# A change to a kernel

A Trainium2 kernel in Tile. Each change is traced through the code before it is run; then its result is given, and at the end why.

## The inputs

From the reference program:

~~~python
D_MODEL = 1024
BATCH = 1
SEQ = 512
DEPTH = 1
CONV_WIDTH = D_MODEL // 2
CONV_KERNEL = 31
N_HEADS = 8
HEAD_DIM = 64
ATT_WIDTH = N_HEADS * HEAD_DIM
N_BRANCH = 2
D_FF = -(-8 * D_MODEL // (3 * 256)) * 256
IN_COLS = 2 * CONV_WIDTH + 3 * ATT_WIDTH + N_BRANCH * D_MODEL
Q_BLOCK = 128
EPS = 1e-6
FOX_HEADS = 8
FOX_WIDTH = FOX_HEADS * HEAD_DIM
DIFF_HEADS = 4
DIFF_QK_DIM = 64
DIFF_V_DIM = 2 * DIFF_QK_DIM
DIFF_WIDTH = DIFF_HEADS * DIFF_V_DIM
MIX_WIDTH = FOX_WIDTH + DIFF_WIDTH
D_FF_2 = ((8 * D_MODEL + 767) // 768) * 256
BLOCK_Q = 128
NEG_INF = -1e30
SPLIT_SIZES = (
    FOX_WIDTH,
    FOX_WIDTH,
    FOX_WIDTH,
    FOX_HEADS,
    2 * DIFF_HEADS * DIFF_QK_DIM,
    2 * DIFF_HEADS * DIFF_QK_DIM,
    DIFF_WIDTH,
)
IN_WIDTH = sum(SPLIT_SIZES)
_drawn_inputs = setup_inputs
def setup_inputs(seed=0):
    out = dict(first_inputs(seed))
    for name, value in second_inputs(seed + 1).items():
        if name != "x":
            out[name + "_2"] = value
    return out
def setup_inputs(seed=0):
    import zlib
    import numpy as np
    out = dict(_drawn_inputs(seed))
    spreads = {}
    factors = {'pre_mix_g': 4.247,
     'post_mix_g': 4.002,
     'pre_ffn_g': 4.256,
     'post_ffn_g': 5.415,
     'conv_b': 4.513,
     'conv_ln_g': 7.31,
     'conv_ln_b': 7.859,
     'mix_norm_g_2': 4.346,
     'lambda_q1_2': 200.0,
     'lambda_k1_2': 4.554,
     'lambda_q2_2': 84.72,
     'lambda_k2_2': 23.272,
     'diff_norm_g_2': 24.225,
     'ffn_norm_g_2': 5.349,
     'final_norm_g_2': 23.182}
    for name, (base, spread) in spreads.items():
        noise = np.random.default_rng([zlib.crc32(name.encode()), seed]).standard_normal(out[name].shape)
        drawn = base * np.exp(spread * noise) if base else spread * noise
        out[name] = __import__('jax').numpy.asarray(drawn.astype(out[name].dtype))
    for name, factor in factors.items():
        out[name] = (out[name] * factor).astype(out[name].dtype)
    return out
~~~

## The kernel

This version passes the check below.

~~~python
from contextlib import ExitStack
import numpy as np
import concourse.bass as bass
import concourse.tile as tile
from concourse import mybir
from concourse.act_sets import SETS
F32 = mybir.dt.float32
FR = mybir.dt.float32r
BF = mybir.dt.bfloat16
AF = mybir.ActivationFunctionType
ALU = mybir.AluOpType
AX = mybir.AxisListType
D, S, H, HD = 1024, 512, 8, 64
P, HALF = 128, 256
KC = D // P
FC = 2816 // P
TAPS = 31
EPS = 1e-6
NEG = -1e30
FLT_MAX = 3.4028234e38
SET_ID = {s.name: i for i, s in enumerate(SETS)}
ACT_SET = {
    AF.Exp: SET_ID["natural_log_exp_and_others"],
    AF.Ln: SET_ID["natural_log_exp_and_others"],
    AF.Sigmoid: SET_ID["sigmoid_and_others"],
    AF.Silu: SET_ID["silu_and_others"],
}
VEC = {}
def _vec_layout():
    o = 0
    for name, n in [
        ("ada_b", 48), ("pre_mix_g", 8), ("post_mix_g", 8), ("pre_ffn_g", 8), ("post_ffn_g", 8),
        ("conv_b", 4), ("conv_ln_g", 4), ("conv_ln_b", 4), ("conv_w", 4 * TAPS),
        ("mix_norm_g_2", 8), ("ffn_norm_g_2", 8), ("final_norm_g_2", 8), ("diff_norm_g_2", 1), ("b_forget_2", 1),
    ]:
        VEC[name] = o
        o += n
    return o
NVEC = _vec_layout()
CONST = {}
def _const_layout():
    o = 0
    for name, n in [
        ("ident", 128), ("negtri", 128), ("mask_strict", 128), ("mask_causal", 128),
        ("alibi_l", 512), ("alibi_r", 2048), ("rows", 4), ("heads", 8), ("triones", 512),
    ]:
        CONST[name] = (o, n)
        o += n
    return o
NCONST = _const_layout()
def shape_constants():
    c = np.zeros((P, NCONST), np.float32)
    def put(name, a):
        o, n = CONST[name]
        c[: a.shape[0], o:o + n] = a
    i = np.arange(P)
    put("ident", np.eye(P, dtype=np.float32))
    put("negtri", np.where(i[:, None] >= i[None, :], -1.0, 0.0))
    put("mask_strict", np.where(i[:, None] < i[None, :], 0.0, NEG))
    put("mask_causal", np.where(i[None, :] <= i[:, None], 0.0, NEG))
    t = np.arange(S)
    put("alibi_l", np.stack([t, np.ones(S)]))
    r = np.zeros((2, 4, S))
    for h in range(4):
        slope = 2.0 ** (-2.0 * (h + 1))
        r[0, h] = -slope
        r[1, h] = slope * t
    put("alibi_r", r.reshape(2, 4 * S))
    put("rows", np.tile(np.eye(4), (8, 1)))
    put("heads", np.repeat(np.eye(8), 4, axis=0))
    put("triones", np.concatenate([(i[:, None] <= i[None, :]).astype(np.float32), np.ones((P, S - P))], 1))
    return c
RAW = 4
BUFS = {"w": 12, "h": 16, "o": 16, "s": 12, "c": 34, "g": 2}
BANKS = {"z": 3, "t": 2, "a": 1, "p": 2}
ALL_BANKS = "zzzttapp"
class Kernel:
    def __init__(self, tc, ctx, a):
        self.tc, self.nc, self.a = tc, tc.nc, a
        self.const = ctx.enter_context(tc.tile_pool(name="const", bufs=1))
        self.rawp = ctx.enter_context(tc.tile_pool(name="raw", bufs=RAW))
        self.slots = ctx.enter_context(tc.tile_pool(name="slots", bufs=1))
        self.small = ctx.enter_context(tc.tile_pool(name="small", bufs=16))
        self.psum = ctx.enter_context(tc.tile_pool(name="psum", bufs=1, space=bass.MemoryType.PSUM))
        self.set = self.load = None
        self.in_set = []
        self.n = 0
    def slot(self, tag="s", w=S, dtype=F32, name="s"):
        self.n += 1
        return self.slots.tile([P, w], dtype, name=f"{name}{self.n}", tag=tag, bufs=BUFS[tag], padded_shape=[P, S])
    def pair(self, tag, w=S, name="p"):
        return self.slot(tag, w, FR, name + "h"), self.slot(tag, w, FR, name + "l")
    def bank(self, tag="p", name="b"):
        self.n += 1
        return self.psum.tile([P, S], F32, name=f"{name}{self.n}", tag=tag, bufs=BANKS[tag])
    def tiny(self, name="t"):
        self.n += 1
        return self.small.tile([P, 4], F32, name=f"{name}{self.n}", tag="t")
    def col(self, name, n=KC):
        return self.const.tile([P, n], F32, name=name)
    def act(self, out, in_, func, **kw):
        want = ACT_SET.get(func)
        if want is None:
            return self.nc.scalar.activation(out=out, in_=in_, func=func, **kw)
        if want != self.set:
            load = self.nc.scalar.add_instruction(mybir.InstLoadActFuncSet(
                name=self.nc.get_next_instruction_name(), engine=mybir.EngineType.Activation, ins=[], outs=[],
                act_func_set_id=want))
            for name in self.in_set:
                self.after(load, name)
            self.set, self.load, self.in_set = want, load, [load.ins.name]
        ins = self.nc.scalar.activation(out=out, in_=in_, func=func, **kw)
        self.after(ins, self.load.ins.name)
        self.in_set.append(ins.ins.name)
        return ins
    def after(self, ins, name):
        self.tc.add_manual_dep(ins.ins, name, mybir.DependencyInfo(
            mybir.DependencyClass.NoSync, mybir.DependencyReason.DATA), reason="order of activation tables")
    def stt(self, out, in0, scalar, in1, op0, op1, eng=None):
        (eng or self.nc.vector).scalar_tensor_tensor(out=out, in0=in0, scalar=scalar, in1=in1, op0=op0, op1=op1)
    def mm(self, out, lhsT, rhs, start=False, stop=False):
        self.nc.tensor.matmul(out, lhsT=lhsT, rhs=rhs, start=start, stop=stop, skip_group_check=True)
    def mm3(self, out, a, b, start=False, stop=False):
        self.mm(out, a[0], b[0], start=start)
        self.mm(out, a[0], b[1])
        self.mm(out, a[1], b[0], stop=stop)
    def split(self, hi, lo, src, eng=None):
        self.nc.scalar.copy(out=hi, in_=src)
        (eng or self.nc.vector).tensor_sub(out=lo, in0=src, in1=hi.bitcast(F32))
    def stream(self, items):
        self.items = items
        self.raw, self.units = {}, {}
        self.next_dma = self.next_item = self.got = self.made = 0
    def prefetch(self):
        while self.next_dma < len(self.items) and self.next_dma < self.next_item + RAW:
            i = self.next_dma
            ap = self.items[i][1]
            t = self.rawp.tile([P, ap.shape[-1]], F32, name=f"raw{i}", tag="raw", padded_shape=[P, 1024])
            self.nc.sync.dma_start(out=t, in_=ap)
            self.raw[i] = t
            self.next_dma += 1
    def ready(self, n):
        while self.made < n and self.next_item < len(self.items):
            self.prefetch()
            i = self.next_item
            t = self.raw.pop(i)
            tag, _, f = self.items[i]
            if f is None:
                tiles = []
                for o in range(0, t.shape[-1], S):
                    w = min(S, t.shape[-1] - o)
                    hl = self.pair(tag, w, "w")
                    self.split(hl[0], hl[1], t[:, o:o + w], self.nc.gpsimd if self.made < KC else None)
                    tiles.append(hl)
                self.units[self.made] = tiles
                self.made += 1
            else:
                f(t)
            self.next_item += 1
            self.prefetch()
    def get(self, ahead=0):
        i = self.got
        self.got += 1
        self.ready(i + 1 + ahead)
        return self.units.pop(i)
    @staticmethod
    def blk(unit, c, w=P):
        hi, lo = unit[c * w // S]
        o = c * w % S
        return hi[:, o:o + w], lo[:, o:o + w]
    def rs(self, ss, n, width, tag="s"):
        r = self.slot(tag, width, name="r")
        self.act(r, ss, AF.Ln, scale=1.0 / n, bias=self.eps)
        self.act(r, r, AF.Exp, scale=-0.5)
        return r
    def colsum(self, acc, w, bank="t"):
        hi, lo = self.pair("s", w, "sum")
        self.nc.vector.tensor_copy(out=hi, in_=acc)
        self.nc.vector.tensor_sub(out=lo, in0=acc, in1=hi.bitcast(F32))
        ps = self.bank(bank, "ss")
        self.mm(ps[:, :w], self.ones, hi, start=True)
        self.mm(ps[:, :w], self.ones, lo, stop=True)
        return ps[:, :w]
    def sumsq(self, srcs, w=S):
        acc = None
        for src in srcs:
            sq = self.slot(name="sq")
            if isinstance(src, tuple):
                n = w // len(src)
                for e, part in enumerate(src):
                    self.act(sq[:, e * n:(e + 1) * n], part, AF.Square)
            else:
                self.act(sq[:, :w], src, AF.Square)
            if acc is None:
                acc = sq
            else:
                self.nc.vector.tensor_add(out=acc[:, :w], in0=acc[:, :w], in1=sq[:, :w])
        return acc
    def chain(self, half, y, gp, gs, sh, h, out=None):
        nc, x = self.nc, self.x
        sl = slice(half * HALF, half * HALF + HALF)
        part = lambda t, o: t[o // 2][:, o % 2 * HALF:o % 2 * HALF + HALF]
        if gp is not None:
            y0 = self.slot(name="y0")
            nc.scalar.copy(out=y0, in_=y[0])
            src = [y0] + y[1:]
            acc = self.sumsq(src)
            nc.vector.tensor_add(out=acc[:, :HALF], in0=acc[:, :HALF], in1=acc[:, HALF:])
            r = self.rs(self.colsum(acc[:, :HALF], HALF, "zt"[half]), D, HALF)
            for o in range(KC):
                t = self.slot(w=HALF, name="t")
                self.stt(t, part(src, o), gp[:, o:o + 1], r, ALU.mult, ALU.mult)
                nc.gpsimd.tensor_add(out=x[o][:, sl], in0=x[o][:, sl], in1=t)
        else:
            for o in range(KC):
                nc.vector.tensor_add(out=x[o][:, sl], in0=x[o][:, sl], in1=part(y, o))
        acc = self.sumsq([(x[2 * b][:, sl], x[2 * b + 1][:, sl]) for b in range(4)])
        nc.vector.tensor_add(out=acc[:, :HALF], in0=acc[:, :HALF], in1=acc[:, HALF:])
        r = self.rs(self.colsum(acc[:, :HALF], HALF, "zt"[half]), D, HALF)
        for o in range(KC):
            t = self.slot(w=HALF, name="t")
            self.stt(t, x[o][:, sl], gs[:, o:o + 1], r, ALU.mult, ALU.mult)
            if out is not None:
                nc.sync.dma_start(out=out[o][:, sl], in_=t)
                continue
            hh, hl = h[o][0][:, sl], h[o][1][:, sl]
            if sh is not None:
                self.act(hh, t, AF.Identity, bias=sh[:, o:o + 1])
                self.stt(hl, t, sh[:, o:o + 1], hh.bitcast(F32), ALU.add, ALU.subtract)
            else:
                self.split(hh, hl, t)
    def tile_product(self, h, tag="p"):
        u = self.get()
        ps = self.bank(tag, "pp")
        for c in range(KC):
            self.mm3(ps, self.blk(u, c), h[c], start=c == 0, stop=c == KC - 1)
        return ps
    def half_products(self, units, ps, h, half):
        sl = slice(half * HALF, half * HALF + HALF)
        for j, u in enumerate(units):
            for c in range(KC):
                self.mm3(ps[:, j * HALF:j * HALF + HALF], self.blk(u, c), (h[c][0][:, sl], h[c][1][:, sl]),
                         start=c == 0 and j == 0, stop=c == KC - 1 and j == 1)
    def token_product(self, h):
        ps = [self.bank(t, "tv") for t in "zzzt"]
        for c in range(KC):
            if c % 2 == 0:
                u = self.get()
            for b in range(4):
                ts = slice(b * P, b * P + P)
                self.mm3(ps[b], (h[c][0][:, ts], h[c][1][:, ts]), u[c % 2], start=c == 0, stop=c == KC - 1)
        return ps
    def stacked(self, ps):
        out = []
        for b in range(4):
            two = []
            for e in range(2):
                t = self.slot("c", dtype=FR, name="v")
                v = t.rearrange("p (h e d) -> p h e d", e=2, d=HD)
                src = ps[b][:, e * HALF:e * HALF + HALF].rearrange("p (h d) -> p h d", d=HD)
                self.split(v[:, :, 0, :], v[:, :, 1, :], src)
                two.append(t)
            out.append(two)
        return out
    def residual_product(self, nk, xs, last, args):
        tags = list(ALL_BANKS)
        ya = [self.bank(t, "ya") for t in tags[:4]]
        yb = None
        held = {}
        def half(y, k, hf):
            sl = slice(hf * HALF, hf * HALF + HALF)
            for o in range(KC):
                self.mm3(y[o // 2][:, o % 2 * HALF:o % 2 * HALF + HALF], self.blk(held[k], o),
                         (xs[k][0][:, sl], xs[k][1][:, sl]), start=k == 0 and o % 2 == 0, stop=k == nk - 1 and o % 2 == 1)
        def second(k):
            nonlocal yb
            if yb is None:
                yb = [self.bank(t, "yb") for t in tags[4:]]
            half(yb, k, 1)
            held[k] = xs[k] = None
        for k in range(nk):
            held[k] = self.get()
            half(ya, k, 0)
            if k < nk - last:
                second(k)
        self.chain(0, ya, *args)
        for k in range(nk - last, nk):
            second(k)
        return lambda: self.chain(1, yb, *args)
    def ffn_evac(self, g, gate, up, sl):
        s = self.slot(w=sl.stop - sl.start, name="sg")
        self.act(s, gate, AF.Silu)
        self.nc.vector.tensor_mul(out=s, in0=s, in1=up)
        self.split(g[0][:, sl], g[1][:, sl], s)
    def ffn(self, h, norms):
        first = 4
        new_g = lambda j: self.pair("o" if j < 8 else "c", name="g")
        units = [[self.get(), self.get()] for _ in range(first)]
        g = []
        for hf, tags in enumerate(("zzzt", "tapz")):
            if hf:
                norms()
            sl = slice(hf * HALF, hf * HALF + HALF)
            ps = [self.bank(t, "fh") for t in tags]
            for j in range(first):
                self.half_products(units[j], ps[j], h, hf)
            todo = [(j, ps[j], sl) for j in range(first)] if not hf else todo + [(j, ps[j], sl) for j in range(first)]
        g = [new_g(j) for j in range(first)]
        for j, b, sl in todo:
            self.ffn_evac(g[j], b[:, :HALF], b[:, HALF:], sl)
        ps = todo = None
        units = None
        for j in range(first, FC):
            gate, up = self.tile_product(h, "p"), self.tile_product(h, "z")
            g.append(new_g(j))
            self.ffn_evac(g[j], gate, up, slice(0, S))
        return g
    def kconst(self, name, dtype=None):
        o, n = CONST[name]
        t = self.const.tile([P, n], F32, name="f_" + name) if dtype is None else self.slot(w=n, name="f_" + name)
        self.nc.scalar.dma_start(out=t, in_=self.a["consts"][:, o:o + n])
        if dtype is None:
            return t
        r = self.const.tile([P, n], dtype, name="k_" + name)
        self.nc.vector.tensor_copy(out=r, in_=t)
        return r
    def query_key(self, h, qd, kd, p):
        qd[p], kd[p] = self.pair("c", name="q"), self.pair("c", name="k")
        self.query_key_evac(self.tile_product(h), self.tile_product(h), qd[p], kd[p], slice(0, S))
    def query_key_evac(self, q_ps, k_ps, q, k, sl):
        self.act(q[0][:, sl], q_ps, AF.Copy, scale=0.125)
        self.stt(q[1][:, sl], q_ps, 0.125, q[0][:, sl].bitcast(F32), ALU.mult, ALU.subtract)
        self.split(k[0][:, sl], k[1][:, sl], k_ps)
    def run(self):
        nc, a = self.nc, self.a
        vec = self.const.tile([P, NVEC], F32, name="vec")
        V = self.V = lambda name, i=0, n=1: vec[:, VEC[name] + i:VEC[name] + i + n]
        mods = self.col("mods", 48)
        self.eps = self.col("eps", 1)
        nc.vector.memset(self.eps, EPS)
        x = self.x = [self.slot("c", name="x") for _ in range(KC)]
        for c in range(KC):
            nc.sync.dma_start(out=x[c], in_=a["x_t"][c])
        cb = [self.slot("c", name="cb") for _ in range(2)]
        for e in range(2):
            nc.scalar.dma_start(out=cb[e], in_=a["c"][:, e * S:e * S + S].to_broadcast([P, S]))
        nc.scalar.dma_start(out=vec, in_=a["vec"])
        fill = self.slot(w=P, name="fill")
        self.ones = self.const.tile([P, P], FR, name="ones")
        self.negones = self.const.tile([P, P], FR, name="negones")
        nc.vector.memset(fill, 1.0)
        nc.vector.tensor_copy(out=self.ones, in_=fill)
        nc.vector.tensor_scalar(out=self.negones, in0=fill, scalar1=-1.0, scalar2=None, op0=ALU.mult)
        def ada(j):
            def f(t):
                for e in range(2):
                    nc.vector.tensor_tensor_reduce(
                        out=t[:, e * S:e * S + S], in0=t[:, e * S:e * S + S], in1=cb[e], scale=1.0,
                        scalar=mods[:, j:j + 1] if e else V("ada_b", j), op0=ALU.mult, op1=ALU.add, accum_out=mods[:, j:j + 1])
            return None, a["ada_t"][j], f
        def w(name, js, tags="w"):
            return [(tags[min(n, len(tags) - 1)], a[name][j], None) for n, j in enumerate(js)]
        items = []
        for k in range(KC):
            items += [ada(8 + k), ada(k)] + w("w_u", [k])
        items += w("w_qk", [0, 4]) + w("w_v", range(4))
        later = []
        for n in range(H):
            if n % 2 and n < 7:
                later += w("w_qk", [(n + 1) // 2, 4 + (n + 1) // 2])
            later += w("w_g", [2 * n, 2 * n + 1])
        later += w("w_co", range(4)) + w("w_ao", range(4))
        mods_left = list(range(16, 24)) + list(range(32, 40)) + list(range(24, 32))
        for n, it in enumerate(later):
            items += [it]
            if n % 5 != 4 and mods_left:
                items += [ada(mods_left.pop(0))]
        assert not mods_left
        items += w("w_o", range(8), "wwwccccc")
        items += w("w_fi", range(8), "wwwccccc")
        for j in range(8):
            items += w("w_fi", [8 + j]) + [ada(40 + j)]
        items += w("w_fi", range(16, 2 * FC))
        items += w("w_fo", range(FC - 8)) + w("w_fo", range(FC - 8, FC), "wwwooooc")
        items += w("w_fqk", [0, 4, 1, 5, 2, 6], "wwwccc")
        items += [("w", a["w_flog"], None)] + w("w_fv", range(4)) + w("w_fqk", [3, 7])
        items += w("w_dqk", [0, 4]) + w("w_dv", range(4))
        for p in range(1, 4):
            items += w("w_dqk", [p, 4 + p])
        items += w("w_out_f", range(4)) + w("w_out_d", range(4), "wwwc")
        items += w("w_fi2", range(8), "wwwccccc") + w("w_fi2", range(8, 2 * FC))
        items += w("w_fo2", range(FC - 8)) + w("w_fo2", range(FC - 8, FC), "wwwooooc")
        self.stream(items)
        self.prefetch()
        for e in range(2):
            self.act(cb[e], cb[e], AF.Silu)
        r = self.rs(self.colsum(self.sumsq(x), S), D, S, "c")
        gs1 = self.col("gs1")
        h = []
        ps = [self.bank(t, "u") for t in ALL_BANKS]
        for k in range(KC):
            u = self.get()
            nc.vector.tensor_scalar(out=gs1[:, k:k + 1], in0=mods[:, 8 + k:9 + k], scalar1=1.0,
                                    scalar2=V("pre_mix_g", k), op0=ALU.add, op1=ALU.mult)
            t = self.slot(name="t")
            hh, hl = self.pair("h", name="h")
            self.stt(t, x[k], gs1[:, k:k + 1], r, ALU.mult, ALU.mult)
            self.act(hh, t, AF.Identity, bias=mods[:, k:k + 1])
            self.stt(hl, t, mods[:, k:k + 1], hh.bitcast(F32), ALU.add, ALU.subtract)
            h.append((hh, hl))
            for o in (0, 4, 1, 5, 2, 6, 3, 7):
                self.mm3(ps[o], self.blk(u, o), h[k], start=k == 0, stop=k == KC - 1)
        x = self.x = r = None
        ug = []
        for j in range(4):
            ug.append(self.slot("c", name="u"))
            self.act(ug[j], ps[4 + j], AF.Sigmoid)
            nc.vector.tensor_mul(out=ug[j], in0=ug[j], in1=ps[j])
        ps = None
        self.ident = self.kconst("ident")
        self.ident_b = self.const.tile([P, P], BF, name="ident_b")
        nc.vector.tensor_copy(out=self.ident_b, in_=self.ident)
        self.negtri = self.kconst("negtri", FR)
        self.mask_strict = self.kconst("mask_strict", BF)
        self.mask_causal = self.kconst("mask_causal", BF)
        y = [self.slot("c", name="y") for _ in range(4)]
        qd, kd = {}, {}
        self.query_key(h, qd, kd, 0)
        vs = self.stacked(self.token_product(h))
        self.conv_pool(ug, y)
        att, gate = [], []
        todo = self.stick_logits(qd[0], kd[0], 0)
        for hd in range(H):
            p = hd // 2
            z, todo = todo, None
            sp = self.stick_keep(z)
            if hd + 1 < H:
                n = hd + 1
                if hd % 2 and hd < 7:
                    self.query_key(h, qd, kd, n // 2)
                todo = self.stick_logits(qd[n // 2], kd[n // 2], n)
            if hd % 2 == 0:
                both = self.slot(name="att")
            self.head_sum(self.stick_weights(z, sp), vs, hd, both)
            if hd % 2:
                att.append(self.pair("o", name="att"))
                self.split(att[p][0], att[p][1], both)
                qd.pop(p), kd.pop(p)
            for j in range(2):
                ps = self.tile_product(h)
                gate.append(self.slot("c", name="gate"))
                nc.scalar.copy(out=gate[-1], in_=ps)
            if hd == 2:
                self.conv_vector(ug, y)
        vs = ug = None
        conv = self.conv_norm(y)
        y = None
        for j in range(16):
            self.act(gate[j], gate[j], AF.Sigmoid)
        for j in range(8):
            if j % 2 == 0:
                u = self.get()
            ps = self.bank(name="yc")
            for c in range(4):
                self.mm3(ps, self.blk(u, j % 2 * 4 + c), conv[c], start=c == 0, stop=c == 3)
            nc.vector.tensor_mul(out=gate[j], in0=gate[j], in1=ps)
        conv = None
        x = self.x = [self.slot("c", name="x") for _ in range(KC)]
        for c in range(KC):
            self.after(nc.scalar.dma_start(out=x[c], in_=a["x_t"][c]), self.load.ins.name)
        merged = []
        for j in range(8):
            if j % 2 == 0:
                u = self.get()
            ps = self.bank(name="ya")
            for c in range(4):
                self.mm3(ps, self.blk(u, j % 2 * 4 + c), att[c], start=c == 0, stop=c == 3)
            t = gate[8 + j]
            nc.vector.tensor_mul(out=t, in0=t, in1=ps)
            nc.vector.tensor_add(out=t, in0=t, in1=gate[j])
            merged.append(self.pair("o" if j < 4 else "c", name="m"))
            self.split(merged[j][0], merged[j][1], t)
        att = gate = None
        gp1, gs2, gp2 = self.col("gp1"), self.col("gs2"), self.col("gp2")
        nc.vector.tensor_mul(out=gp1, in0=mods[:, 16:24], in1=V("post_mix_g", 0, 8))
        self.stt(gs2, mods[:, 32:40], 1.0, V("pre_ffn_g", 0, 8), ALU.add, ALU.mult)
        new_h = lambda: [self.pair("h", name="h") for _ in range(KC)]
        h = new_h()
        norms = self.residual_product(KC, merged, 8, (gp1, gs2, mods[:, 24:32], h))
        g = self.ffn(h, norms)
        cb = None
        nc.vector.tensor_mul(out=gp2, in0=mods[:, 40:48], in1=V("post_ffn_g", 0, 8))
        h = new_h()
        norms = self.residual_product(FC, g, 8, (gp2, V("mix_norm_g_2", 0, 8), None, h))
        units = [[self.get(), self.get()] for _ in range(3)]
        for p in range(3):
            qd[p], kd[p] = self.pair("c", name="q"), self.pair("c", name="k")
        for hf, tags in enumerate(("zzz", "tap")):
            if hf:
                norms()
            sl = slice(hf * HALF, hf * HALF + HALF)
            ps = [self.bank(t, "qk") for t in tags]
            for p in range(3):
                self.half_products(units[p], ps[p], h, hf)
            for p in range(3):
                self.query_key_evac(ps[p][:, :HALF], ps[p][:, HALF:], qd[p], kd[p], sl)
        ps = None
        units = None
        rows = self.forget_rows(h)
        vs = self.stacked(self.token_product(h))
        fox = []
        todo = self.fox_logits(qd, kd, rows, 0)
        for hd in range(H):
            e, rc = self.softmax(todo)
            self.scaled(e, rc)
            todo = None
            if hd == 3:
                self.query_key(h, qd, kd, 3)
            if hd + 1 < H:
                todo = self.fox_logits(qd, kd, rows, hd + 1)
            if hd % 2 == 0:
                both = self.slot(name="fox")
            self.head_sum(self.transposed(e), vs, hd, both)
            if hd % 2:
                fox.append(self.pair("o", name="fox"))
                self.split(fox[hd // 2][0], fox[hd // 2][1], both)
                qd.pop(hd // 2), kd.pop(hd // 2)
        vs = rows = None
        self.query_key(h, qd, kd, 0)
        dv = [self.pair("c", name="dv") for _ in range(4)]
        for b, ps in enumerate(self.token_product(h)):
            self.split(dv[b][0], dv[b][1], ps)
        self.diff_start()
        diff = []
        for p in range(4):
            if p:
                self.query_key(h, qd, kd, p)
            diff.append(self.diff(qd.pop(p), kd.pop(p), dv, p))
        dv = None
        x = self.x
        for j in range(8):
            if j % 2 == 0:
                u = self.get()
            ps = self.bank(name="yf")
            for c in range(4):
                self.mm3(ps, self.blk(u, j % 2 * 4 + c), fox[c], start=c == 0, stop=c == 3)
            nc.vector.tensor_add(out=x[j], in0=x[j], in1=ps)
        fox = None
        h = new_h()
        norms = self.residual_product(4, diff, 4, (None, V("ffn_norm_g_2", 0, 8), None, h))
        g = self.ffn(h, norms)
        self.residual_product(FC, g, 8, (None, V("final_norm_g_2", 0, 8), None, None, a["out"]))()
    def conv_tap(self, u, y, c, k):
        nc, V = self.nc, self.V
        w, d = V("conv_w", c * TAPS + k), TAPS - 1 - k
        if d == 0:
            nc.vector.tensor_scalar(out=y[c], in0=u[c], scalar1=w, scalar2=V("conv_b", c), op0=ALU.mult, op1=ALU.add)
        else:
            self.stt(y[c][:, d:], u[c][:, :S - d], w, y[c][:, d:], ALU.mult, ALU.add)
    def conv_vector(self, u, y):
        for k in range(TAPS - 1, -1, -1):
            for c in (0, 1):
                self.conv_tap(u, y, c, k)
    def conv_pool(self, u, y):
        nc, V = self.nc, self.V
        for k in range(TAPS - 1, -1, -1):
            d = TAPS - 1 - k
            for c in (2, 3):
                w = V("conv_w", c * TAPS + k)
                if d == 0:
                    nc.gpsimd.tensor_scalar(out=y[c], in0=u[c], scalar1=w, scalar2=V("conv_b", c), op0=ALU.mult, op1=ALU.add)
                else:
                    t = self.slot("g", name="g")
                    nc.gpsimd.tensor_scalar(out=t[:, d:], in0=u[c][:, :S - d], scalar1=w, scalar2=None, op0=ALU.mult)
                    nc.gpsimd.tensor_add(out=y[c][:, d:], in0=y[c][:, d:], in1=t[:, d:])
    def conv_norm(self, y):
        nc, V = self.nc, self.V
        acc = self.slot(name="acc")
        nc.vector.tensor_add(out=acc, in0=y[0], in1=y[1])
        nc.vector.tensor_add(out=acc, in0=acc, in1=y[2])
        nc.vector.tensor_add(out=acc, in0=acc, in1=y[3])
        mean = self.slot(name="mean")
        nc.scalar.mul(out=mean, in_=self.colsum(acc, S, "p"), mul=1.0 / (4 * P))
        for c in range(4):
            nc.vector.tensor_sub(out=y[c], in0=y[c], in1=mean)
        r = self.rs(self.colsum(self.sumsq(y), S, "p"), 4 * P, S)
        out = []
        for c in range(4):
            nc.vector.tensor_mul(out=y[c], in0=y[c], in1=r)
            self.act(y[c], y[c], AF.Silu, scale=V("conv_ln_g", c), bias=V("conv_ln_b", c))
        for c in range(4):
            out.append(self.pair("o", name="co"))
            self.split(out[c][0], out[c][1], y[c])
        return out
    T_AT = {0: (0, 0), 1: (1, 0), 3: (1, 384), 2: (2, 0)}
    T_W = (512, 512, 256)
    Q_AT = {3: (0, 0), 2: (1, 0), 0: (1, 384), 1: (2, 0)}
    def head_sum(self, at, vs, hd, dst):
        nc = self.nc
        ps = self.bank("a", "av")
        for i in (0, 1, 3, 2):
            b, o = self.T_AT[i]
            w = S - P * i
            v = vs[i][hd // 4][:, hd % 4 * P:hd % 4 * P + P]
            self.mm(ps[:, i * P:], v, at[b][0][:, o:o + w], start=i == 0)
            self.mm(ps[:, i * P:], v, at[b][1][:, o:o + w], stop=i == 2)
        rows = slice(64 * (hd % 2), 64 * (hd % 2) + 64)
        nc.scalar.copy(out=dst[rows], in_=ps[HD:])
        nc.vector.tensor_add(out=dst[rows], in0=dst[rows], in1=ps[:HD])
    def stick_logits(self, q, k, hd):
        rows = slice(64 * (hd % 2), 64 * (hd % 2) + 64)
        z = [self.bank(t) for t in ("zzz", "ttz")[hd % 2]]
        seen = set()
        for i in (0, 1, 3, 2):
            b, o = self.T_AT[i]
            ks = slice(i * P, i * P + P)
            self.mm3(z[b][:, o:o + S - P * i], (k[0][rows, ks], k[1][rows, ks]), (q[0][rows, i * P:], q[1][rows, i * P:]),
                     start=b not in seen)
            seen.add(b)
            self.mm(z[b][:, o:o + P], self.ident_b, self.mask_strict, stop=True)
        return z
    def stick_keep(self, z):
        sp = []
        for b in range(3):
            w = self.T_W[b]
            t = self.slot(w=w, name="e")
            self.act(t, z[b][:, :w], AF.Abs)
            self.act(t, t, AF.Exp, scale=-1.0)
            self.act(t, t, AF.Ln, bias=1.0)
            self.stt(t, z[b][:, :w], 0.0, t, ALU.max, ALU.add)
            sp.append(self.pair("s", w, "sp"))
            self.split(sp[b][0], sp[b][1], t)
        return sp
    def stick_weights(self, z, sp):
        for i in (0, 1, 3, 2):
            b, o = self.T_AT[i]
            for j in range(i, 4):
                bj, oj = self.T_AT[j]
                w = S - P * j
                oi = o + P * (j - i)
                for part in sp[bj]:
                    self.mm(z[b][:, oi:oi + w], self.negtri if j == i else self.negones, part[:, oj:oj + w], stop=True)
        ah = []
        for b in range(3):
            w = self.T_W[b]
            t = self.slot(w=w, name="e")
            self.act(t, z[b][:, :w], AF.Exp)
            ah.append(self.pair("s", w, "a"))
            self.split(ah[b][0], ah[b][1], t)
        return ah
    def forget_rows(self, h):
        nc, V = self.nc, self.V
        u = self.get()
        ps = self.bank("p", "fl")
        for c in range(KC):
            self.mm3(ps[:32, :], self.blk(u, c, 32), h[c], start=c == 0, stop=c == KC - 1)
        z, e = self.slot(name="fz"), self.slot(name="fe")
        self.act(z[:32], ps[:32], AF.Identity, bias=V("b_forget_2")[:32])
        self.act(e[:32], z[:32], AF.Abs)
        self.act(e[:32], e[:32], AF.Exp, scale=-1.0)
        self.act(e[:32], e[:32], AF.Ln, bias=1.0)
        self.stt(z[:32], z[:32], 0.0, e[:32], ALU.min, ALU.subtract)
        tri, tri_r = self.slot(name="tri"), self.slot(dtype=FR, name="trir")
        o, n = CONST["triones"]
        nc.sync.dma_start(out=tri, in_=self.a["consts"][:, o:o + n])
        nc.vector.tensor_copy(out=tri_r, in_=tri)
        tp = self.bank("p", "ft")
        for j in range(4):
            nc.tensor.transpose(tp[:, 32 * j:32 * j + 32], z[:32, j * P:j * P + P], self.ident[:32, :32])
        f = self.pair("s", P, "ft")
        self.split(f[0], f[1], tp[:, :P])
        cp = self.bank("p", "fc")
        for j in range(4):
            for e_ in range(2):
                self.mm(cp[:32, j * P:], f[e_][:, 32 * j:32 * j + 32], tri_r[:, :S - j * P], start=j == 0 and e_ == 0, stop=True)
        ch, cl = self.pair("s", name="ch")
        self.split(ch[:32], cl[:32], cp[:32])
        rows, heads, sel = self.col("rowsel", 4), self.col("headsel", 8), self.col("rowsel2", 4)
        for t, nm in ((rows, "rows"), (heads, "heads")):
            o, n = CONST[nm]
            nc.sync.dma_start(out=t, in_=self.a["consts"][:, o:o + n])
        nc.vector.tensor_add(out=sel[:, 0:1], in0=rows[:, 2:3], in1=rows[:, 3:4])
        nc.vector.tensor_add(out=sel[:, 1:2], in0=rows[:, 0:1], in1=rows[:, 1:2])
        nc.vector.tensor_scalar(out=sel[:, 2:4], in0=rows[:, 2:4], scalar1=-1.0, scalar2=None, op0=ALU.mult)
        L, R = self.slot("c", name="L"), self.slot("c", dtype=FR, name="R")
        hi, lo = ch[:32].bitcast(F32), cl[:32].bitcast(F32)
        for dst, a_, b_, c_ in ((L, rows[:32, 0:1], rows[:32, 1:2], sel[:32, 0:1]), (R, sel[:32, 2:3], sel[:32, 3:4], sel[:32, 1:2])):
            t = self.slot(name="rt")
            nc.vector.tensor_scalar(out=t[:32], in0=lo, scalar1=b_, scalar2=c_, op0=ALU.mult, op1=ALU.add)
            self.stt(dst[:32], hi, a_, t[:32], ALU.mult, ALU.add)
        return L, R, heads
    def logits(self, q, k, rows, bias):
        z = [self.bank("z") for _ in range(3)]
        seen = set()
        for i in (3, 2, 0, 1):
            b, o = self.Q_AT[i]
            w = P * (i + 1)
            dst = z[b][:, o:o + w]
            ts = slice(i * P, i * P + P)
            self.mm3(dst, (q[0][rows, ts], q[1][rows, ts]), (k[0][rows, :w], k[1][rows, :w]), start=b not in seen)
            seen.add(b)
            self.mm(dst, bias[0][:, ts], bias[1][:, :w])
            self.mm(z[b][:, o + i * P:o + w], self.ident_b, self.mask_causal, stop=True)
        return z
    def softmax(self, z):
        nc = self.nc
        nm, rs, rc = self.tiny("nm"), self.tiny("rs"), self.tiny("rc")
        e = [self.slot(w=w, name="e") for w in self.T_W]
        for i in (3, 2, 0, 1):
            b, o = self.Q_AT[i]
            w = P * (i + 1)
            nc.vector.reduce_max(out=nm[:, i:i + 1], in_=z[b][:, o:o + w], axis=AX.X, negate=True)
            self.act(e[b][:, o:o + w], z[b][:, o:o + w], AF.Exp, bias=nm[:, i:i + 1], accum_out=rs[:, i:i + 1])
        nc.vector.reciprocal(out=rc, in_=rs)
        return e, rc
    def transposed(self, e):
        out = []
        for bt, js in enumerate(((0,), (1, 3), (2,))):
            tp = self.bank("t", "tp")
            for j in js:
                ot = self.T_AT[j][1]
                for i in range(j, 4):
                    b, o = self.Q_AT[i]
                    self.nc.tensor.transpose(tp[:, ot + P * (i - j):ot + P * (i - j) + P], e[b][:, o + j * P:o + j * P + P], self.ident)
            w = self.T_W[bt]
            out.append(self.pair("s", w, "pt"))
            self.split(out[bt][0], out[bt][1], tp[:, :w])
        return out
    def fox_logits(self, qd, kd, frows, hd):
        L, R, heads = frows
        Lh = self.slot(dtype=FR, name="Lh")
        self.nc.vector.tensor_scalar(out=Lh[:32], in0=L[:32], scalar1=heads[:32, hd:hd + 1], scalar2=None, op0=ALU.mult)
        rows = slice(64 * (hd % 2), 64 * (hd % 2) + 64)
        return self.logits(qd[hd // 2], kd[hd // 2], rows, (Lh[:32], R[:32]))
    def scaled(self, e, c):
        for i in (3, 2, 0, 1):
            b, o = self.Q_AT[i]
            cs = slice(o, o + P * (i + 1))
            self.nc.vector.tensor_scalar(out=e[b][:, cs], in0=e[b][:, cs], scalar1=c[:, i:i + 1], scalar2=None, op0=ALU.mult)
    def diff_start(self):
        nc, V, a = self.nc, self.V, self.a
        lamv = self.slot(w=256, name="lamv")
        nc.sync.dma_start(out=lamv, in_=a["lam"].to_broadcast([P, 256]))
        lam = self.lam = self.col("lam", 4)
        for e in range(2):
            q = lamv[:, 128 * e:128 * e + 64]
            nc.vector.tensor_tensor_reduce(out=q, in0=q, in1=lamv[:, 128 * e + 64:128 * e + 128], scale=1.0, scalar=0.0,
                                           op0=ALU.mult, op1=ALU.add, accum_out=lam[:, e:e + 1])
        self.act(lam[:, 0:2], lam[:, 0:2], AF.Exp)
        lam_init = 0.8 - 0.6
        nc.vector.tensor_sub(out=lam[:, 2:3], in0=lam[:, 0:1], in1=lam[:, 1:2])
        nc.vector.tensor_scalar(out=lam[:, 2:3], in0=lam[:, 2:3], scalar1=lam_init, scalar2=None, op0=ALU.add)
        nc.vector.tensor_scalar(out=lam[:, 3:4], in0=V("diff_norm_g_2"), scalar1=1.0 - lam_init, scalar2=None, op0=ALU.mult)
        self.alibi_l = self.const.tile([P, S], FR, name="alibi_l")
        t = self.slot(name="al")
        o, n = CONST["alibi_l"]
        nc.sync.dma_start(out=t[:2], in_=a["consts"][:2, o:o + n])
        nc.vector.tensor_copy(out=self.alibi_l[:2], in_=t[:2])
    def diff(self, q, k, dv, hd):
        nc, a, lam = self.nc, self.a, self.lam
        t, ar = self.slot(name="ar"), self.slot(dtype=FR, name="arr")
        o, _ = CONST["alibi_r"]
        nc.sync.dma_start(out=t[:2], in_=a["consts"][:2, o + hd * S:o + hd * S + S])
        nc.vector.tensor_copy(out=ar[:2], in_=t[:2])
        es = [self.softmax(self.logits(q, k, slice(64 * m, 64 * m + 64), (self.alibi_l[:2], ar[:2]))) for m in range(2)]
        (e1, r1), (e2, r2) = es
        es = None
        s2 = self.tiny("s2")
        nc.vector.tensor_scalar(out=s2, in0=r2, scalar1=lam[:, 2:3], scalar2=None, op0=ALU.mult)
        for i in (3, 2, 0, 1):
            b, o = self.Q_AT[i]
            cs = slice(o, o + P * (i + 1))
            nc.vector.tensor_scalar(out=e2[b][:, cs], in0=e2[b][:, cs], scalar1=s2[:, i:i + 1], scalar2=None, op0=ALU.mult)
            self.stt(e1[b][:, cs], e1[b][:, cs], r1[:, i:i + 1], e2[b][:, cs], ALU.mult, ALU.subtract)
        e2 = None
        pt = self.transposed(e1)
        e1 = None
        ps = self.bank("a", "av")
        for j in (0, 1, 3, 2):
            b, o = self.T_AT[j]
            w = S - P * j
            vc = slice(hd * P, hd * P + P)
            self.mm3(ps[:, j * P:], (dv[j][0][:, vc], dv[j][1][:, vc]), (pt[b][0][:, o:o + w], pt[b][1][:, o:o + w]),
                     start=j == 0, stop=j == 2)
        pt = None
        t = self.slot(name="cl")
        nc.vector.tensor_scalar(out=t, in0=ps, scalar1=1e20, scalar2=-1e20, op0=ALU.min, op1=ALU.max)
        self.act(t, t, AF.Square, scale=1.0 / 64)
        ss = self.colsum(t, S)
        m, big, ok = self.slot(name="ms"), self.slot(name="mb"), self.slot(name="ok")
        thr, per, top = FLT_MAX / 4096, 4096.0 / P, 2.0 ** 60
        nc.vector.tensor_scalar(out=m, in0=ss, scalar1=top / per, scalar2=None, op0=ALU.min)
        nc.vector.tensor_scalar(out=big, in0=ss, scalar1=top / per, scalar2=thr, op0=ALU.max, op1=ALU.min)
        nc.vector.tensor_scalar(out=ok, in0=ss, scalar1=thr, scalar2=None, op0=ALU.is_lt)
        self.act(m, m, AF.Ln, scale=per, bias=self.eps)
        self.act(big, big, AF.Ln, scale=per / top)
        nc.vector.tensor_add(out=m, in0=m, in1=big)
        self.act(m, m, AF.Exp, scale=-0.5)
        nc.vector.tensor_mul(out=m, in0=m, in1=ok)
        self.stt(t, ps, lam[:, 3:4], m, ALU.mult, ALU.mult)
        out = self.pair("o", name="diff")
        self.split(out[0], out[1], t)
        return out
def chunks(w):
    return np.ascontiguousarray(w.reshape(w.shape[0] // P, P, w.shape[1]))
def tiles(w, per=1):
    k, n = w.shape
    t = w.reshape(k // P, P, n // (P * per), per, P).transpose(2, 1, 3, 0, 4)
    return np.ascontiguousarray(t.reshape(n // (P * per), P, per * k))
def chunk_pairs(w):
    k, n = w.shape
    return np.ascontiguousarray(w.reshape(k // (2 * P), 2, P, n).transpose(0, 2, 1, 3).reshape(k // (2 * P), P, 2 * n))
def interleaved(a, b):
    return np.ascontiguousarray(np.stack([tiles(a), tiles(b)], 1).reshape(-1, P, a.shape[0]))
def device_inputs(i):
    i = {k: np.asarray(v) for k, v in i.items()}
    vec = np.zeros((P, NVEC), np.float32)
    def put(name, v, n):
        vec[: v.shape[0], VEC[name]:VEC[name] + n] = v
    def cols(v):
        return v.reshape(-1, P).T
    for name in ("ada_b", "pre_mix_g", "post_mix_g", "pre_ffn_g", "post_ffn_g", "conv_b", "conv_ln_g", "conv_ln_b",
                 "mix_norm_g_2", "ffn_norm_g_2", "diff_norm_g_2"):
        v = cols(i[name][0])
        put(name, v, v.shape[1])
    put("final_norm_g_2", cols(i["final_norm_g_2"]), 8)
    cw = i["conv_w"][0]
    put("conv_w", cw.T.reshape(4, P, TAPS).transpose(1, 0, 2).reshape(P, 4 * TAPS), 4 * TAPS)
    put("b_forget_2", np.repeat(i["b_forget_2"][0], 4)[:, None], 1)
    w_in, w2 = i["w_in"][0], i["w_in_2"][0]
    ff = i["w_ffn_in"][0]
    fl = np.repeat(w2[:, 1536:1544], 4, axis=1)
    return {
        "x_t": chunks(i["x"][0].T),
        "c": i["c"],
        "vec": vec,
        "consts": shape_constants(),
        "lam": np.concatenate([i[f"lambda_{n}_2"] for n in ("q1", "k1", "q2", "k2")], 1),
        "ada_t": np.ascontiguousarray(i["ada_w"][0].T.reshape(48, P, D)),
        "w_u": chunks(w_in[:, :1024]),
        "w_qk": tiles(w_in[:, 1024:2048]),
        "w_v": chunk_pairs(w_in[:, 2048:2560]),
        "w_g": tiles(w_in[:, 2560:]),
        "w_co": tiles(i["w_conv_out"][0], 2),
        "w_ao": tiles(i["w_att_out"][0], 2),
        "w_o": chunks(i["w_o"][0]),
        "w_fi": interleaved(ff[:, :2816], ff[:, 2816:]),
        "w_fo": chunks(i["w_ffn_out"][0]),
        "w_fqk": tiles(w2[:, :1024]),
        "w_flog": np.ascontiguousarray(fl.reshape(KC, P, 32).transpose(1, 0, 2).reshape(P, KC * 32)),
        "w_fv": chunk_pairs(w2[:, 1024:1536]),
        "w_dqk": tiles(w2[:, 1544:2568]),
        "w_dv": chunk_pairs(w2[:, 2568:]),
        "w_out_f": tiles(i["w_out_2"][0][:512], 2),
        "w_out_d": chunks(i["w_out_2"][0][512:]),
        "w_fi2": interleaved(i["w_gate_2"][0], i["w_up_2"][0]),
        "w_fo2": chunks(i["w_down_2"][0]),
    }
def kernel(**inputs):
    import concourse.bacc as bacc
    from concourse.bass_utils import run_bass_kernel_spmd
    arrays = device_inputs(inputs)
    nc = bacc.Bacc("TRN2", target_bir_lowering=False, num_devices=1)
    aps = {n: nc.dram_tensor("in_" + n, v.shape, F32, kind="ExternalInput").ap() for n, v in arrays.items()}
    aps["out"] = nc.dram_tensor("out_t", (KC, P, S), F32, kind="ExternalOutput").ap()
    with tile.TileContext(nc) as tc, ExitStack() as ctx:
        Kernel(tc, ctx, aps).run()
    r = run_bass_kernel_spmd(nc, [{"in_" + n: v for n, v in arrays.items()}], core_ids=[0])
    out = r.results[0]["out_t"]
    return np.ascontiguousarray(out.reshape(D, S).T).reshape(1, S, D)
~~~

## The check

Each version is built for the chip and then run in the instruction-level simulator with its race detector on. The run must end, and the outputs must be finite and agree with the reference within bounds. A version can fail by a data race, a semaphore race, a deadlock, NaN or inf, wrong values, a read of memory that it has not written, or a refusal by the build. The simulator fills memory that was never written with NaN and refuses most reads of bytes that still belong to an earlier tile. Tile gives a tile its slot at its first write; tiles of one tag take their slots in the order in which the code first writes them, while other ready work may be reordered; a deadlock over slots is found when the kernel is built. The race detector takes semaphore waits and drains, with what follows from them, as order. Queue order serves between TensorE's matmuls and transposes, except in the row-tile case below; on another engine it does not order a compute instruction's write after an earlier compute instruction's read, whatever the distance. It also counts as data races, when nothing orders them, two engines on one PSUM bank and 32-partition quadrant, reads included; two matmuls from different row tiles of one tiling mode into one bank and quadrant; and two Pool instructions in which different Q7 cores both read or both write the same 16 partitions, the cores being counted from each operand's start partition. A wait on an engine's compute instruction covers its earlier compute instructions. Most reads of SBUF or PSUM bytes last written under another tensor's name are refused, padding included.

## Change 1, to the kernel above

~~~diff
--- before.py
+++ after.py
@@ -71,7 +71,7 @@
     put("triones", np.concatenate([(i[:, None] <= i[None, :]).astype(np.float32), np.ones((P, S - P))], 1))
     return c
 RAW = 4
-BUFS = {"w": 12, "h": 16, "o": 16, "s": 12, "c": 34, "g": 2}
+BUFS = {"w": 12, "h": 16, "o": 16, "s": 12, "x": 8, "c": 16, "u": 12}
 BANKS = {"z": 3, "t": 2, "a": 1, "p": 2}
 ALL_BANKS = "zzzttapp"
 class Kernel:
@@ -294,7 +294,7 @@
         self.split(g[0][:, sl], g[1][:, sl], s)
     def ffn(self, h, norms):
         first = 4
-        new_g = lambda j: self.pair("o" if j < 8 else "c", name="g")
+        new_g = lambda j: self.pair("o" if j < 8 else "c" if j < 16 else "u", name="g")
         units = [[self.get(), self.get()] for _ in range(first)]
         g = []
         for hf, tags in enumerate(("zzzt", "tapz")):
@@ -324,8 +324,8 @@
         r = self.const.tile([P, n], dtype, name="k_" + name)
         self.nc.vector.tensor_copy(out=r, in_=t)
         return r
-    def query_key(self, h, qd, kd, p):
-        qd[p], kd[p] = self.pair("c", name="q"), self.pair("c", name="k")
+    def query_key(self, h, qd, kd, p, tag="c"):
+        qd[p], kd[p] = self.pair(tag, name="q"), self.pair(tag, name="k")
         self.query_key_evac(self.tile_product(h), self.tile_product(h), qd[p], kd[p], slice(0, S))
     def query_key_evac(self, q_ps, k_ps, q, k, sl):
         self.act(q[0][:, sl], q_ps, AF.Copy, scale=0.125)
@@ -338,10 +338,10 @@
         mods = self.col("mods", 48)
         self.eps = self.col("eps", 1)
         nc.vector.memset(self.eps, EPS)
-        x = self.x = [self.slot("c", name="x") for _ in range(KC)]
+        x = self.x = [self.slot("x", name="x") for _ in range(KC)]
         for c in range(KC):
             nc.sync.dma_start(out=x[c], in_=a["x_t"][c])
-        cb = [self.slot("c", name="cb") for _ in range(2)]
+        cb = [self.slot("u", name="cb") for _ in range(2)]
         for e in range(2):
             nc.scalar.dma_start(out=cb[e], in_=a["c"][:, e * S:e * S + S].to_broadcast([P, S]))
         nc.scalar.dma_start(out=vec, in_=a["vec"])
@@ -376,8 +376,8 @@
             if n % 5 != 4 and mods_left:
                 items += [ada(mods_left.pop(0))]
         assert not mods_left
-        items += w("w_o", range(8), "wwwccccc")
-        items += w("w_fi", range(8), "wwwccccc")
+        items += w("w_o", range(8), "wwwooooc")
+        items += w("w_fi", range(8), "wwwcccoo")
         for j in range(8):
             items += w("w_fi", [8 + j]) + [ada(40 + j)]
         items += w("w_fi", range(16, 2 * FC))
@@ -388,7 +388,7 @@
         for p in range(1, 4):
             items += w("w_dqk", [p, 4 + p])
         items += w("w_out_f", range(4)) + w("w_out_d", range(4), "wwwc")
-        items += w("w_fi2", range(8), "wwwccccc") + w("w_fi2", range(8, 2 * FC))
+        items += w("w_fi2", range(8), "wwwcccoo") + w("w_fi2", range(8, 2 * FC))
         items += w("w_fo2", range(FC - 8)) + w("w_fo2", range(FC - 8, FC), "wwwooooc")
         self.stream(items)
         self.prefetch()
@@ -413,7 +413,7 @@
         x = self.x = r = None
         ug = []
         for j in range(4):
-            ug.append(self.slot("c", name="u"))
+            ug.append(self.slot("u", name="u"))
             self.act(ug[j], ps[4 + j], AF.Sigmoid)
             nc.vector.tensor_mul(out=ug[j], in0=ug[j], in1=ps[j])
         ps = None
@@ -423,7 +423,7 @@
         self.negtri = self.kconst("negtri", FR)
         self.mask_strict = self.kconst("mask_strict", BF)
         self.mask_causal = self.kconst("mask_causal", BF)
-        y = [self.slot("c", name="y") for _ in range(4)]
+        y = [self.slot("u", name="y") for _ in range(4)]
         qd, kd = {}, {}
         self.query_key(h, qd, kd, 0)
         vs = self.stacked(self.token_product(h))
@@ -448,7 +448,7 @@
                 qd.pop(p), kd.pop(p)
             for j in range(2):
                 ps = self.tile_product(h)
-                gate.append(self.slot("c", name="gate"))
+                gate.append(self.slot("x" if len(gate) < 8 else "o", name="gate"))
                 nc.scalar.copy(out=gate[-1], in_=ps)
             if hd == 2:
                 self.conv_vector(ug, y)
@@ -465,7 +465,7 @@
                 self.mm3(ps, self.blk(u, j % 2 * 4 + c), conv[c], start=c == 0, stop=c == 3)
             nc.vector.tensor_mul(out=gate[j], in0=gate[j], in1=ps)
         conv = None
-        x = self.x = [self.slot("c", name="x") for _ in range(KC)]
+        x = self.x = [self.slot("x", name="x") for _ in range(KC)]
         for c in range(KC):
             self.after(nc.scalar.dma_start(out=x[c], in_=a["x_t"][c]), self.load.ins.name)
         merged = []
@@ -478,7 +478,7 @@
             t = gate[8 + j]
             nc.vector.tensor_mul(out=t, in0=t, in1=ps)
             nc.vector.tensor_add(out=t, in0=t, in1=gate[j])
-            merged.append(self.pair("o" if j < 4 else "c", name="m"))
+            merged.append(self.pair("c" if j < 4 else "u", name="m"))
             self.split(merged[j][0], merged[j][1], t)
         att = gate = None
         gp1, gs2, gp2 = self.col("gp1"), self.col("gs2"), self.col("gp2")
@@ -494,7 +494,7 @@
         norms = self.residual_product(FC, g, 8, (gp2, V("mix_norm_g_2", 0, 8), None, h))
         units = [[self.get(), self.get()] for _ in range(3)]
         for p in range(3):
-            qd[p], kd[p] = self.pair("c", name="q"), self.pair("c", name="k")
+            qd[p], kd[p] = self.pair("u", name="q"), self.pair("u", name="k")
         for hf, tags in enumerate(("zzz", "tap")):
             if hf:
                 norms()
@@ -515,7 +515,7 @@
             self.scaled(e, rc)
             todo = None
             if hd == 3:
-                self.query_key(h, qd, kd, 3)
+                self.query_key(h, qd, kd, 3, "u")
             if hd + 1 < H:
                 todo = self.fox_logits(qd, kd, rows, hd + 1)
             if hd % 2 == 0:
@@ -526,7 +526,7 @@
                 self.split(fox[hd // 2][0], fox[hd // 2][1], both)
                 qd.pop(hd // 2), kd.pop(hd // 2)
         vs = rows = None
-        self.query_key(h, qd, kd, 0)
+        self.query_key(h, qd, kd, 0, "u")
         dv = [self.pair("c", name="dv") for _ in range(4)]
         for b, ps in enumerate(self.token_product(h)):
             self.split(dv[b][0], dv[b][1], ps)
@@ -534,7 +534,7 @@
         diff = []
         for p in range(4):
             if p:
-                self.query_key(h, qd, kd, p)
+                self.query_key(h, qd, kd, p, "u")
             diff.append(self.diff(qd.pop(p), kd.pop(p), dv, p))
         dv = None
         x = self.x
@@ -570,7 +570,7 @@
                 if d == 0:
                     nc.gpsimd.tensor_scalar(out=y[c], in0=u[c], scalar1=w, scalar2=V("conv_b", c), op0=ALU.mult, op1=ALU.add)
                 else:
-                    t = self.slot("g", name="g")
+                    t = self.slot("u", name="g")
                     nc.gpsimd.tensor_scalar(out=t[:, d:], in0=u[c][:, :S - d], scalar1=w, scalar2=None, op0=ALU.mult)
                     nc.gpsimd.tensor_add(out=y[c][:, d:], in0=y[c][:, d:], in1=t[:, d:])
     def conv_norm(self, y):
@@ -589,7 +589,7 @@
             nc.vector.tensor_mul(out=y[c], in0=y[c], in1=r)
             self.act(y[c], y[c], AF.Silu, scale=V("conv_ln_g", c), bias=V("conv_ln_b", c))
         for c in range(4):
-            out.append(self.pair("o", name="co"))
+            out.append(self.pair("c", name="co"))
             self.split(out[c][0], out[c][1], y[c])
         return out
     T_AT = {0: (0, 0), 1: (1, 0), 3: (1, 384), 2: (2, 0)}
@@ -682,7 +682,7 @@
         nc.vector.tensor_add(out=sel[:, 0:1], in0=rows[:, 2:3], in1=rows[:, 3:4])
         nc.vector.tensor_add(out=sel[:, 1:2], in0=rows[:, 0:1], in1=rows[:, 1:2])
         nc.vector.tensor_scalar(out=sel[:, 2:4], in0=rows[:, 2:4], scalar1=-1.0, scalar2=None, op0=ALU.mult)
-        L, R = self.slot("c", name="L"), self.slot("c", dtype=FR, name="R")
+        L, R = self.slot("o", name="L"), self.slot("o", dtype=FR, name="R")
         hi, lo = ch[:32].bitcast(F32), cl[:32].bitcast(F32)
         for dst, a_, b_, c_ in ((L, rows[:32, 0:1], rows[:32, 1:2], sel[:32, 0:1]), (R, sel[:32, 2:3], sel[:32, 3:4], sel[:32, 1:2])):
             t = self.slot(name="rt")
~~~

### Trace

1. The diff, hunk by hunk.
   - `BUFS`: "c" goes from 34 to 16, "g" (2) is removed, "x": 8 and "u": 12 are added.
   - `new_g`: j<8 "o", j<16 "c", the rest "u".
   - `query_key` gains a `tag` argument.
   - First `x`: "x". `cb`: "u".
   - `w_o`: "wwwooooc". `w_fi` and `w_fi2`: "wwwcccoo".
   - `ug`, `y`: "u".
   - Gates 0-7: "x"; gates 8-15: "o".
   - Second `x`: "x".
   - `merged`: "c" for j<4, else "u".
   - Fox and diff q/k: "u", at three call sites and in the half-product block.
   - Conv scratch: "u". `conv_norm` output: "c".
   - `L`, `R`: "o".
   - No engine, bank, index or arithmetic changes.

2. Space and names. Before: 12+16+16+12+34+2 = 92 slots of [P, 512] F32. After: 12+16+16+12+8+16+12 = 92. The space is equal. The only user of "g" was `t = self.slot("g", name="g")`, now "u", so no `BUFS` lookup misses. Every `slot` pads to `[P, S]`, so mixed dtypes fit one tag.

3. The rule for slots: a tile waits at its first write until an earlier tile's accessors are done, and first writes within a tag keep code order. A 1024-wide unit takes 4 slots, since `pair` runs twice. The passing code already depends on late releases: `x` (8) plus g 8..21 (28) is 36 in a "c" of 34. There g[20] and g[21] wait for residual matmuls that stand later in the code. A full tag is therefore harmful only if it closes a cycle.

4. Tag "x". Order: x 8, gates 0-7, x 8. `gate[0]` needs the first x released; its last readers are the `stt` calls of the u loop. The second x is written by `nc.scalar.dma_start(out=x[c], ...)`, while gate[c] is read later, in `tensor_add(out=t, in0=t, in1=gate[j])`. Does that close a cycle? The add needs gate[8+j], a "p" bank, w_ao and att, none of them from x. `merged` then goes to "c" and "u". x is first touched in `chain`. The DMA therefore waits and other ready work passes it. Its `after` edge names only the earlier sigmoid load. No cycle.

5. Tag "u", first part. cb 2 and ug 4. y is declared as four tiles, but `conv_pool` writes y[2] and y[3] first, then 60 scratch tiles, and y[0], y[1] are first written in `conv_vector`. Slots: 2+4+2 = 8, leaving 4 for scratch. Trips: at k=30 and d=0, y[2] and y[3] are written; at k=29, scratch tiles 1 and 2; at k=15, tiles 29 and 30; at k=0, 59 and 60. Each is freed by the Pool add after it. y[0] comes after scratch 60 in tag order, so `conv_vector` starts late. Does the Pool chain need anything behind y[0]? It reads only ug, V, its own scratch and y[2:4]. Heads 3 to 7 use "w", "s", "c", "x", "o" and banks. `conv_norm`'s `acc` stands after all head tiles in "s", so it blocks none of them. This costs delay only: 2+4+4 = 10, plus two scratch tiles, fits 12.

6. Tag "u", onward. merged 4..7 takes 8 beside cb's 2, after y and ug end in `conv_norm`. g 16..21 takes 12, which needs cb gone. Its last reader is ada(47), the item after w_fi[15], consumed before ffn's j=8. merged 4..7 ends in `second`. q/k for three p take 3×4 = 12, replacing g 16..21, whose last use is `second(14..21)`. Those matmuls read held weights and g into "tapp" banks and need no q/k. At hd 3, `query_key(3, "u")` needs p=0, whose logits for heads 0 and 1 were issued at hd 0 or before. Diff p=0 takes p=1's slots and later ones follow likewise. In ffn2, g 16..21 finds q/k finished.

7. Tag "c". `r` takes 1 and ends in the u loop. q/k 0 takes 4 and vs 8; q/k 1, at hd 1, makes 16 exactly. q/k 2 at hd 3 waits for p=0, read only by `stick_logits` 0 and 1, already traced. The conv pairs (8) wait for q/k and vs, which no conv result feeds. merged 0..3 gives 8+8. w_o[7] takes 4, once conv is done.
   - w_fi 3,4,5 take 12: merged 0..3 (8) and w_o[7] (4) leave 4 free, and the rest come after `second`, which is independent of the ffn.
   - g 8..15 takes 16, after w_fi 3..5 finish in the hf=1 products. w_fo[21] needs 4, from g[8] and g[9], finished by `second(8)` and `second(9)` since 8 < 14.
   - w_fqk 3..5 take 12 after `second(14)`, `second(15)` and `second(21)`. Then vs 8, dv 8, w_out_d[3] 4 and w_fi2 12 each follow a finished user.

8. Tag "o". att0, att1, gates 8-9, att2, gates 10-13, att3, gates 14-15: 8+8 = 16. w_o 3..6 takes 16 after the merged loop, whose splits write "c" and "u" and so do not wait on w_o. w_fi 6 and 7 take 8 from w_o 3 and 4 after their `second`. g 0..3 takes 8 more, making 16. g 4..7 waits for w_fi 6 and 7, whose last products need only h and banks. w_fo 17..20 takes 16 over g 0..7, finished for k<14.
   - L and R (2), fox (8) and diff (8) come to 18. diff[3] needs slots of L and R, last read at `fox_logits` for head 7. w_fi2 6 and 7 take fox's slots, then g 0..3 takes diff's.

9. Cross-tag check at the first residual, the tightest place. Can `chain(0)` wait on `second`, and `second` on `chain(0)`? `second(k)` needs w_o[k], merged[k] and banks t, a, p, p; those banks come from earlier products. `chain(0)` needs ya, x, "s" and h; the old h ends with the gate products. w_o 0..2 fill "w" and w_fi 0..2 follow `second(0..2)`. One direction only.

10. Races and stale bytes. Scratch writes `t[:, d:]` and reads the same span. y[c] is written whole at d=0 before any `y[c][:, d:]`. L and R are written and read on `[:32]`. q/k halves are both written before full reads. Pool operands still start at partition 0, so each core keeps its own partitions; the Trainium skill's GPSIMD engine reference gives core k partitions 16k to 16k+15. Slot reuse across engines is ordered by the tile release. Banks are untouched.

11. Weighing. No count exceeds its tag without a release that is independent of the waiter. The riskiest new access is the second x DMA into gates' slots, closed by `tensor_add(out=t, in0=t, in1=gate[j])`, which needs nothing from x. Next is y[0] behind 60 scratch tiles, closed by the Pool chain reading only ug, V, its own scratch and y[2:4]. What remains open is the builder's scheduler picking an awkward order at the exactly full tags. The forecast is a pass.

Verdict before the run: it passes the check (chance of passing: 85 in 100).

### Result

The version passed the check.

## Why change 1 passed

A near version deadlocked:

~~~text
DeadlockException: Deadlock detected!
Tile v1291_7984 (needed by I-7985, InstTensorCopy from kernel.py::128) is waiting for a slot of tag 'c' of pool 'slots' (bufs=24); all of that tag's slots are held by L1265_7830, R1266_7831, kh1203_7324, kh1207_7328, kh1211_7332, kl1204_7325, kl1208_7329, kl1212_7333, qh1201_7322, qh1205_7326, qh1209_7330, ql1202_7323, ql1206_7327, ql1210_7331, v1289_7978, v1290_7981, x572_2985, x573_2986, x574_2987, x575_2988, x576_2989, x577_2990, x578_2991, x579_2992.
Tile b1309_8049 (needed by I-8056, InstMatmult from kernel.py::122) is waiting for a slot of tag 'z' of pool 'psum' (bufs=3); all of that tag's slots are held by b1308_8048, tv1270_7839, tv1271_7840.
[cut]
~~~

From that version to this one (the hunks that bear on the fault; 12 others are left out):

~~~diff
--- before.py
+++ after.py
@@ -72,5 +72,5 @@
     return c
 RAW = 4
-BUFS = {"w": 12, "h": 16, "o": 16, "s": 12, "c": 24, "g": 2, "u": 8, "b": 2}
+BUFS = {"w": 12, "h": 16, "o": 16, "s": 12, "x": 8, "c": 16, "u": 12}
 BANKS = {"z": 3, "t": 2, "a": 1, "p": 2}
 ALL_BANKS = "zzzttapp"
@@ -466,5 +466,5 @@
             nc.vector.tensor_mul(out=gate[j], in0=gate[j], in1=ps)
         conv = None
-        x = self.x = [self.slot("c", name="x") for _ in range(KC)]
+        x = self.x = [self.slot("x", name="x") for _ in range(KC)]
         for c in range(KC):
             self.after(nc.scalar.dma_start(out=x[c], in_=a["x_t"][c]), self.load.ins.name)
@@ -495,5 +495,5 @@
         units = [[self.get(), self.get()] for _ in range(3)]
         for p in range(3):
-            qd[p], kd[p] = self.pair("c", name="q"), self.pair("c", name="k")
+            qd[p], kd[p] = self.pair("u", name="q"), self.pair("u", name="k")
         for hf, tags in enumerate(("zzz", "tap")):
             if hf:
@@ -683,5 +683,5 @@
         nc.vector.tensor_add(out=sel[:, 1:2], in0=rows[:, 0:1], in1=rows[:, 1:2])
         nc.vector.tensor_scalar(out=sel[:, 2:4], in0=rows[:, 2:4], scalar1=-1.0, scalar2=None, op0=ALU.mult)
-        L, R = self.slot("c", name="L"), self.slot("c", dtype=FR, name="R")
+        L, R = self.slot("o", name="L"), self.slot("o", dtype=FR, name="R")
         hi, lo = ch[:32].bitcast(F32), cl[:32].bitcast(F32)
         for dst, a_, b_, c_ in ((L, rows[:32, 0:1], rows[:32, 1:2], sel[:32, 0:1]), (R, sel[:32, 2:3], sel[:32, 3:4], sel[:32, 1:2])):
~~~

The place that could most easily have broken is `vs = self.stacked(self.token_product(h))` in the second block. `token_product` holds each of its banks "zzzt" until `stacked` has written that bank's two "c" tiles, eight in all, while the q/k pairs stay live until `fox_logits`, which writes three "z" tiles.

In the near version "c" is 24. The message lists 8 x, 12 q/k tiles, L, R and two v: 24, so v1291 waits. Two token banks, tv1270 and tv1271, hold "z" beside b1308, and b1309 waits for a "z" bank that only the remaining splits would free. q/k, L and R are freed only by logits, and x lives on to the residual add. The ring closes.

Here x is in "x", `self.pair("u", name="q")` takes the 12 tiles, and `L, R = self.slot("o", name="L")` takes the other two. "c" then holds only weight units left by `half_products`, whose matmuls wait on no vs, so all eight fit in 16. The first kernel had 34 against 8+12+2+8 = 30. The rule comes from the message and code: a tile needed to free a bank must not wait on tiles that the bank's next user frees.

On a chip. No chip run of this version is shown, and a pass in the simulator leaves that open.

The trace in hindsight. The forecast was right, but the deciding place got only half a line: step 7's "Then vs 8 ... each follow a finished user", with no look at the "z" banks it must free.

False words:
- Step 3, "g[20] and g[21] wait": 34-8 = 26 slots hold 13 pairs, g 8..20, so only g[21] waits.
- Step 6, "consumed before ffn's j=8": `ready` stops once w_fi[15] is made, so ada(47) runs in j=8's first `get`, still before g[8].
- Step 7, "after `second(14)`, `second(15)` and `second(21)`": g 10..13 free 8 slots first; only the third unit needs g[14] and g[15], and none needs w_fo[21]'s slots.
- Step 6, "after y and ug end in `conv_norm`": `conv_norm` reads only y; ug is last read in `conv_pool` and `conv_vector`. In the same step the last use of g 16..21 is `second(16..21)`, not `second(14..21)`.
- Step 7, "The conv pairs (8) wait for q/k and vs": the 8 slots of q/k 2 and 3 are enough for them.

The pass settles the doubt left over the scheduler at the exactly full tags.

To carry over. When tiles are moved between slot tags, check every place where PSUM banks are freed only by writing new tiles: add up what the tag holds then, and see whether those holders are released by work that needs the same banks.
